# A change to a kernel

A Trainium2 kernel in raw Bass. Each change is traced through the code before it is run; then its result is given, and at the end why.

## The inputs

From the reference program:

~~~python
D_MODEL = 1024
BATCH = 1
SEQ = 256
DEPTH = 2
EPS = 1e-6
D_FF = -(-8 * D_MODEL // (3 * 256)) * 256
POOL_WINDOWS = (2, 4, 8, 16)
POOL_WIDTH = D_MODEL // 2
POOL_GROUP = POOL_WIDTH // len(POOL_WINDOWS)
HGRN_HEADS = 4
HGRN_DK = 128
HGRN_DV = (D_MODEL // 2) // HGRN_HEADS
HGRN_CHUNK = 64
HGRN_KW = HGRN_HEADS * HGRN_DK
HGRN_VW = HGRN_HEADS * HGRN_DV
HYB_IN = POOL_WIDTH + 2 * HGRN_KW + 2 * HGRN_VW
HYB_OUT = POOL_WIDTH + HGRN_VW
DIL_GROUPS = ((128, 1), (512, 4), (2048, 16))
ATT_HEADS_PER_GROUP = 8
ATT_HEAD_DIM = 64
ATT_GROUP_WIDTH = ATT_HEADS_PER_GROUP * ATT_HEAD_DIM
N_ATT_HEADS = len(DIL_GROUPS) * ATT_HEADS_PER_GROUP
ATT_QKV = 3 * len(DIL_GROUPS) * ATT_GROUP_WIDTH
ATT_OUT = ATT_GROUP_WIDTH
REL_BUCKETS = 32
REL_MAX_DIST = 2048
N_HYB = (DEPTH + 1) // 2
N_ATT = DEPTH // 2
HEAD_DIM = 128
BLOCK = 128
GRID_W = 64
NEG_INF = -1e30
RET_HEADS = D_MODEL // 256
RET_DK = 128
RET_DV = 256
RET_CHUNK = 128
RET_THETA = 10000.0
SWA_KV_HEADS = 2
def setup_inputs(seed=0):
    out = dict(first_inputs(seed))
    for name, value in second_inputs(seed + 1).items():
        if name != "x":
            out[name + "_2"] = value
    return out
def setup_inputs(seed=0):
    import zlib
    import numpy as np
    out = dict(_drawn_inputs(seed))
    spreads = {}
    factors = {'ret_norm_2': 4.264,
     'swa_q_norm_2': 8.0,
     'swa_k_norm_2': 8.0,
     'swa_sink_2': 8.0,
     'ax_q_norm_2': 8.0,
     'ax_k_norm_2': 8.0}
    for name, (base, spread) in spreads.items():
        noise = np.random.default_rng([zlib.crc32(name.encode()), seed]).standard_normal(out[name].shape)
        drawn = base * np.exp(spread * noise) if base else spread * noise
        out[name] = __import__('jax').numpy.asarray(drawn.astype(out[name].dtype))
    for name, factor in factors.items():
        out[name] = (out[name] * factor).astype(out[name].dtype)
    return out
~~~

## The kernel

This version passes the check below. Parts that the changes do not touch are left out, as marked.

~~~python
from contextlib import ExitStack
import concourse.bass as bass
from concourse import mybir
F32 = mybir.dt.float32
F32R = mybir.dt.float32r
ALU = mybir.AluOpType
ACT = mybir.ActivationFunctionType
AX = mybir.AxisListType.X
P = 128
S = 256
D = 1024
KD = D // P
EPS = 1e-6
# ... lines 14 to 24 left out
DIL_SCALE = DE ** -0.5
# ... lines 26 to 39 left out
LOADS = _n
HALVES = 2 * LOADS
BLOCK0 = {"hyb_in": 0, "qkv": 5, "even_in": 14, "odd_in": 23}
Y_DONE = [2 * FIRST[_name] for _name in ("ffn0", "qkv", "ffn1", "even_in", "mlp0", "odd_in", "mlp1")] + [HALVES]
# ... lines 44 to 66 left out
def program(nc, t):
    with ExitStack() as ctx:
# ... lines 69 to 74 left out
        ps = ctx.enter_context(nc.psum_tensor("ps", [P, 8, 512], F32))
# ... lines 76 to 81 left out
        hhi, hlo = hboth[:, 0, :, :], hboth[:, 1, :, :]
# ... lines 83 to 89 left out
        stat = sb(ctx, "stat", [P, 16])
        small = sb(ctx, "small", [P, 6, 16])
        diag = sb(ctx, "diag", [P, P])
        with ExitStack() as first:
            ada_ring = sb(first, "ada_ring", [P, 4, D])
            acc_a = sb(first, "acc_a", [P, D])
            scrow = sb(first, "scrow", [P, D])
            gg = sb(first, "gg", [P, 2, D])
            grow = sb(first, "grow", [P, D])
            with ExitStack() as r:
                xn1 = sb(r, "xn1", [P, 2, D])
# ... lines 101 to 128 left out
        with ExitStack() as r:
            xn2 = sb(r, "xn2", [P, 2, D])
# ... lines 131 to 160 left out
        def flat(bank, n=2):
# ... lines 162 to 166 left out
        def unpaired(ap, n=1):
            return ap.rearrange("p (a t i) -> p a i t", a=n, i=2)
        def in_order(ap, n=1):
            return ap.rearrange("p (a i t) -> p a i t", a=n, i=2)
# ... lines 171 to 178 left out
            if b in (12, 13):
                return (6, 1)[b - 12]
            if b < 14:
                return 2 * (b % 3)
            return 4 + 2 * ((b - (14 if b < 23 else 23)) % 2)
        def free_for(b):
            return b - 1 if b > 14 else b - 2
# ... lines 186 to 194 stand in the diff
        TURN_BANKS[3] = TURN_BANKS[1]
        def turned_ps(j, k):
            banks = TURN_BANKS[j]
            second = banks[k] in banks[:k]
            return ps[:, banks[k], second * S:(second + 1) * S]
        def bank_last(j, k):
            return max(i for i in range(KD) if TURN_BANKS[j][i] == TURN_BANKS[j][k])
        def h32_slot(j, k):
            return xn_of(j)[1][:, (k // 2) % 2, (k % 2) * S:(k % 2 + 1) * S]
# ... lines 204 to 208 left out
        def next_halves(j):
            H0 = Y_DONE[j - 1]
            return H0 + 2, H0 + 3
        SCALED = ((0, 1), (1, 4), (4, KD))
# ... lines 213 to 216 left out
        def xn_of(j):
            return (xn1, h321) if j < 4 else (xn2, h322)
# ... lines 219 to 269 left out
        def _(sp):
# ... lines 271 to 323 left out
            sp.dma_start(x[:, :, :], t["x"][0].rearrange("(t p) n -> p t n", p=P)).then_inc(s["x_in"], 16)
# ... lines 325 to 350 left out
            for i, (tt, c) in enumerate(((0, slice(0, 512)), (0, slice(512, D)), (1, slice(0, 512)),
                                         (1, slice(512, 768)), (1, slice(768, D)))):
                sp.wait_ge(s["x_ready"], 4 * 7 + i + 1)
# ... lines 354 to 356 left out
        def _(pool):
# ... lines 358 to 375 left out
            def gain_row(j):
                if j:
                    pool.wait_ge(s["gates_ready"], j)
                pool.dma_start(grow[:, :], row_of(t["norm_post"][j // 2, j % 2], D)).then_inc(s["grow_in"], 16)
# ... lines 380 to 393 left out
            pool.wait_ge(s["x_ready"], 4 * 1)
            bias_row(2)
            pool.wait_ge(s["x_ready"], 4 * 2)
# ... lines 397 to 423 left out
        def _(act):
            A = nc.scalar
            def split(H, it=0):
                if isinstance(it, int) and H >= HALVES:
# ... lines 428 to 431 left out
                if H >= 4:
                    act.wait_ge(s["pe_used"], H - 3 + 12 * it)
                A.copy(whi[:, H % 4, :], raw[:, slot(n), h * HALF:(h + 1) * HALF]).then_inc(s["hi_ready"], 1)
            def evac(b, done, kind, dst, f, tok, it=0, per=0):
                act.wait_ge(s["pe_used"], done + 12 * it)
                pair = pair_of(b)
                if kind == "B":
                    out = f[:, bass.ds(dst + per * it, 4), :].rearrange("p a (i t) -> p a i t", i=2)
                    A.copy(out, unpaired(flat(pair), 4)).then_inc(s["proj_free"], 1)
                elif kind == "A":
                    A.copy(tok[:, :, dst:dst + 512].rearrange("p a (i t) -> p a i t", i=2),
                           unpaired(flat(pair), 2)).then_inc(s["proj_free"], 1)
                else:
                    A.copy(f[:, dst[0]:dst[0] + 2, :].rearrange("p a (i t) -> p a i t", i=2),
                           unpaired(ps[:, pair, :], 2))
                    A.copy(tok[:, :, dst[1]:dst[1] + 256].rearrange("p a (i t) -> p a i t", i=2),
                           unpaired(ps[:, pair + 1, :], 2)) \
# ... lines 449 to 460 left out
            def rsqrt(dst, src, scale, sem_ln, n_ln, sem_r):
                A.activation(dst, src, ACT.Ln, bias=eps[:, 0:1], scale=scale).then_inc(sem_ln, 1)
                act.wait_ge(sem_ln, n_ln)
                A.activation(dst, dst, ACT.Exp, scale=-0.5).then_inc(sem_r, 1)
# ... lines 465 to 467 left out
            eps = small[:, 5, 0:1]
            small_n = [0]
            def square_y(p, i):
                c = slice((i % 2) * 512, (i % 2 + 1) * 512)
                y_ready(act, p, i)
                A.activation(xn_of(p)[0][:, i // 2, c], ps[:, 4 + i, :], ACT.Square,
# ... lines 474 to 486 stand in the diff
                A.activation(dst, half, ACT.Ln, bias=total, scale=1.0 / D).then_inc(s["act_step"], 1)
                act.wait_ge(s["act_step"], small_n[0])
                A.activation(dst, dst, ACT.Exp, scale=-0.5).then_inc(s[sem_root], 1)
            def root_y(p, tt):
                act.wait_ge(s["ssq_y"], 4 * p + 2 * tt + 2)
                root(small[:, 5, 1 + tt:2 + tt], stat[:, 2 * tt + 1:2 * tt + 2], small[:, 5, 5 + tt:6 + tt],
                     "mean_y", 2 * p + tt + 1, "root_y")
            def root_x(j, tt):
                act.wait_ge(s["ssq_x"], 4 * j + 2 * tt + 2)
                root(small[:, 5, 3 + tt:4 + tt], stat[:, 5 + 2 * tt:6 + 2 * tt], small[:, 5, 7 + tt:8 + tt],
                     "mean_x", 2 * j + tt + 1, "root_x")
            def norms(j):
                if j in (1, 2, 3, 4):
# ... lines 500 to 503 left out
                    if j != 3:
                        square_x(j, 0)
                    square_y(j - 1, 3)
                    root_y(j - 1, 1)
                    if j == 3:
                        square_x(j, 0)
                else:
# ... lines 511 to 518 stand in the diff
                    act.wait_ge(s["mod_ready"], KD + j)
                for k in range(KD):
                    if j < 4 and k % 2:
                        act.wait_ge(s["h32_ready"], 4 * (j - 1) + k // 2 + 1)
                        A.copy(hhi[:, k, :], h32_slot(j, k)).then_inc(s["hhi_ready"], 1)
                    elif j < 4:
                        act.wait_ge(s["turned"], 8 * j + bank_last(j, k) + 1)
                        if k >= 4:
                            act.wait_ge(s["hlo_ready"], 8 * j + k - 3)
                        A.activation(h32_slot(j, k), turned_ps(j, k), ACT.Identity, bias=shcol[:, j, k:k + 1],
                                     scale=scol[:, j, k:k + 1])
                        A.activation(hhi[:, k, :], turned_ps(j, k), ACT.Identity, bias=shcol[:, j, k:k + 1],
                                     scale=scol[:, j, k:k + 1]).then_inc(s["hhi_ready"], 1)
                    else:
                        act.wait_ge(s["turned"], 8 * j + bank_last(j, k) + 1)
                        A.activation(hhi[:, k, :], turned_ps(j, k), ACT.Copy,
                                     scale=scol[:, j, k:k + 1]).then_inc(s["hhi_ready"], 1)
                    for H in splits_after(j, k):
                        split(H)
            def swiglu(n, call):
                H0, G = 2 * n, NG1 * call
                def body(g, it=0, before=range(2), after=range(2, 6)):
                    early = isinstance(it, int) and g < 2
                    act.wait_ge(s["pe_used"], H0 + 4 if early and g == 0 else H0 + 6 * g + 2 + 12 * it)
# ... lines 543 to 548 left out
                    if not early:
                        act.wait_ge(s["pe_used"], H0 + 6 * g - 2 + 12 * it)
# ... lines 551 to 564 left out
            def swiglu_summed(n):
# ... lines 566 to 569 left out
                def high(g, it=0):
                    act.wait_ge(s["hid_ready"], G + g + 1 + 2 * it)
                    if not isinstance(it, int) or g >= 2:
                        act.wait_ge(s["pe_used"], H0 + 6 * g - 2 + 12 * it)
# ... lines 574 to 602 left out
            def mlp(n, call, iters):
                H0, G = 2 * n, NG2 * call
                def body(g, it=0, splits=range(4)):
# ... lines 606 to 609 left out
                    if not early:
                        act.wait_ge(s["pe_used"], H0 + 4 * g - 6 + 12 * it)
                    A.activation(hid2[:, g % 3, :], tmp2[:, g % 3, :], ACT.Square).then_inc(s["mhid"], 1)
                    A.activation(hidhi2[:, g % 3, :], tmp2[:, g % 3, :], ACT.Square).then_inc(s["mhid_hi"], 1)
# ... lines 614 to 633 left out
            act.wait_ge(s["ssq_x"], 4)
            A.activation(xn1[:, 1, :], x[:, 1, :], ACT.Copy, scale=small[:, 5, 4:5]).then_inc(s["diag_ready"], 1)
# ... lines 636 to 639 left out
            for k in range(KD):
# ... lines 641 to 646 left out
                if k == 0:
                    act.wait_ge(s["turned"], KD)
# ... lines 649 to 651 left out
                A.activation(h32_slot(0, k), turned_ps(0, k), ACT.Identity, bias=shcol[:, 0, k:k + 1],
                             scale=scol[:, 0, k:k + 1])
                A.activation(hhi[:, k, :], turned_ps(0, k), ACT.Identity, bias=shcol[:, 0, k:k + 1],
                             scale=scol[:, 0, k:k + 1]).then_inc(s["hhi_ready"], 1)
            act.wait_ge(s["lb_step"], 1)
            A.activation(stat[:, 12:16], stat[:, 8:12], ACT.Exp).then_inc(s["lb_act"], 1)
            fl = f1[:, :, :].rearrange("p a b -> p (a b)")
            for b in range(3):
# ... lines 660 to 669 left out
                if b == 1:
                    act.wait_ge(s["proj_free"], 2)
                    A.activation(sq1[:, :, :].rearrange("p a b -> p (a b)"), fl[:, 1024:2048], ACT.Sigmoid,
                                 scale=-1.0).then_inc(s["sig_ready"], 1)
# ... lines 674 to 680 left out
                    for h in range(HL):
                        a = h * S
                        A.activation(bandqk[:, 1024 + a:1024 + a + S], sq1[:, h, :], ACT.Copy,
                                     scale=small[:, 4, 4 + h:5 + h])
# ... lines 685 to 690 left out
            for g in range(4):
                A.activation(y1[:, g, :], ps[:, 6 + g // 2, (g % 2) * S:(g % 2 + 1) * S], ACT.Copy,
                             scale=col("pool_scale", g)).then_inc(s["pool_yc"], 1)
# ... lines 694 to 755 left out
            def dl_exp(p, hd, tt):
                a, n, k = (0, 768, 4 * p + 2 * hd) if tt else (768, 384, 4 * p + 2 * hd + 1)
                act.wait_ge(s["dl_z"], k + 1)
                A.activation(prob2[:, p % 2, hd, a:a + n], prob2[:, p % 2, hd, a:a + n], ACT.Exp, scale=-1.0,
                             bias=small[:, 0, k:k + 1], accum_out=small[:, 1, k:k + 1]).then_inc(s["dl_e"], 1)
# ... lines 761 to 764 left out
            def dl_hi(p):
                act.wait_ge(s["dl_y"], p + 1)
                A.copy(hhi[:, p, :], yd).then_inc(s["dl_yhi"], 1)
# ... lines 768 to 798 left out
            HE, HX = 2 * FIRST["even_in"], 2 * FIRST["even_out"]
# ... lines 800 to 817 left out
            def sw_exp(h):
                act.wait_ge(s["sw_z"], 2 * h + 2)
                for u in range(2):
                    p = prob3[:, h % 3, u * S:(u + 1) * S]
                    A.activation(p, p, ACT.Exp, scale=-1.0, bias=small[:, 0, 2 * h + u:2 * h + u + 1],
                                 accum_out=small[:, 1, 2 * h + u:2 * h + u + 1]).then_inc(s["sw_e"], 1)
# ... lines 824 to 836 left out
            def ret_square(h):
# ... lines 838 to 840 left out
                A.activation(sq3[:, h % 2, :], ps[:, 2, :], ACT.Square).then_inc(s["rt_sq"], 1)
# ... lines 842 to 970 left out
            H0, HO = 2 * FIRST["odd_in"], 2 * FIRST["odd_out"]
# ... lines 972 to 987 left out
            def ax_exp(h):
# ... lines 989 to 991 left out
                for u in range(2):
                    A.activation(prob3[:, h % 3, u * S:(u + 1) * S], ps[:, h % 2, u * S:(u + 1) * S], ACT.Exp,
                                 bias=small[:, 0, 2 * h + u:2 * h + u + 1],
                                 accum_out=small[:, 1, 2 * h + u:2 * h + u + 1]).then_inc(s["ax_e"], 1)
# ... lines 996 to 1005 left out
            act.wait_ge(s["pe_used"], H0 + 2)
# ... lines 1007 to 1035 left out
            act.wait_ge(s["pe_used"], H0 + 12)
# ... lines 1037 to 1046 left out
            A.activation(rs3[:, 0, :], rs3[:, 0, :], ACT.Exp, scale=-0.5).then_inc(s["ax_r"], 1)
# ... lines 1048 to 1073 left out
        def _(dve):
            V = nc.vector
            steps = [0]
            def link(ins):
                steps[0] += 1
                ins.then_inc(s["dve_step"], 1)
                dve.wait_ge(s["dve_step"], steps[0])
            def split(H, it=0):
                if isinstance(it, int) and H >= HALVES:
# ... lines 1083 to 1090 left out
            def gate_items(j, acc, ks):
                for k in ks:
                    l = GATE_ITEMS[j] + k
                    row = ada_landed(l)
                    if k == 0 and j < 2:
                        dve.wait_ge(s[f"wrow_in{j}"], 16)
                        ins = V.scalar_tensor_tensor(out=acc[:, :], in0=row, scalar=sc[:, k:k + 1], in1=gg[:, j, :],
                                                     op0=ALU.mult, op1=ALU.add)
                    elif k == 0:
                        ins = V.tensor_scalar(acc[:, :], row, sc[:, k:k + 1], None, ALU.mult)
                    else:
                        dve.wait_ge(s["ada_step"], l)
                        ins = V.scalar_tensor_tensor(out=acc[:, :], in0=row, scalar=sc[:, k:k + 1], in1=acc[:, :],
                                                     op0=ALU.mult, op1=ALU.add)
                    ins.then_inc(s["ada_step"], 1)
            def weighted_row(row, j, c):
                name, dst, k = ("b_scale", scol, c - KD) if c >= KD else ("b_shift", shcol, c)
                return V.tensor_tensor_reduce(out=row, in0=row, in1=scrow[:, :], scale=1.0, scalar=col(name, 8 * j + k),
                                              op0=ALU.mult, op1=ALU.add, accum_out=dst[:, j, k:k + 1])
# ... lines 1110 to 1117 left out
            def first_chunk(k):
                at = ADA_AT[k]
                dve.wait_ge(raw_in[at % RAW], 16 * (at // RAW + 1))
                weighted_row(raw[:, at % RAW, 0:D], 0, k)
                weighted_row(raw[:, at % RAW, D:], 0, KD + k).then_inc(s["ada_used"], 1)
# ... lines 1123 to 1125 left out
            def first_low(k):
                dve.wait_ge(s["hhi_ready"], k + 1)
                V.tensor_tensor(hlo[:, k, :], h32_slot(0, k), hhi[:, k, :].bitcast(F32), ALU.subtract) \
                    .then_inc(s["hlo_ready"], 1)
            def gate_add(j, bank):
                dve.wait_ge(s["gates_sum"], j + 1)
                dve.wait_ge(s[f"wrow_in{j % 2}"], 16 * (j // 2 + 1))
                V.tensor_tensor(gg[:, j % 2, :], flat(bank), gg[:, j % 2, :], ALU.add).then_inc(s["gate_added"], 1)
# ... lines 1134 to 1144 left out
            r_y, r_x = small[:, 5, 1:3], small[:, 5, 3:5]
            def cols_of(i):
                return slice((i % 2) * 512, (i % 2 + 1) * 512)
            def mean_y(p, tt):
                dve.wait_ge(s["ssq_y"], 4 * p + 2 * tt + 1)
                V.tensor_scalar(small[:, 5, 5 + tt:6 + tt], stat[:, 2 * tt:2 * tt + 1], 1.0 / D, EPS, ALU.mult,
                                ALU.add).then_inc(s["mean_y"], 1)
            def mean_x(j, tt):
                dve.wait_ge(s["ssq_x"], 4 * j + 2 * tt + 1)
                V.tensor_scalar(small[:, 5, 7 + tt:8 + tt], stat[:, 4 + 2 * tt:5 + 2 * tt], 1.0 / D, EPS, ALU.mult,
                                ALU.add).then_inc(s["mean_x"], 1)
            def gate_y(p, i):
                dve.wait_ge(s["ssq_y"], 4 * p + i + 1)
                if i >= 2:
                    dve.wait_ge(s["x_ready"], 4 * p + i - 1)
                V.tensor_tensor(in_order(xn_of(p)[1][:, i % 2, :]), unpaired(ps[:, 4 + i, :]),
                                in_order(gg[:, p % 2, cols_of(i)]), ALU.mult) \
                    .then_inc(s["y_gated"], 1)
            def update_x(p, i):
                tt = i // 2
                dve.wait_ge(s["root_y"], 2 * p + tt + 1)
                dve.wait_ge(s["y_gated"], 4 * p + 2 * tt + 2)
                V.scalar_tensor_tensor(out=x[:, tt, cols_of(i)], in0=xn_of(p)[1][:, i % 2, :],
                                       scalar=r_y[:, tt:tt + 1], in1=x[:, tt, cols_of(i)], op0=ALU.mult,
                                       op1=ALU.add).then_inc(s["x_ready"], 1)
            def add_y(p, i):
                y_ready(dve, p, i)
# ... lines 1172 to 1199 stand in the diff
                    .then_inc(s["xn_ready"], 1)
            def scaled_diag(j, tt):
                dve.wait_ge(s["root_x"], 2 * j + tt + 1)
                V.tensor_scalar(diag[:, :], ident[:, :], r_x[:, tt:tt + 1], None, ALU.mult) \
                    .then_inc(s["diag_ready"], 1)
            def scaled_x1(j):
                dve.wait_ge(s["root_x"], 2 * j + 2)
                for a, b in SCALED:
                    c = slice(a * P, b * P)
                    V.tensor_scalar(xn_of(j)[0][:, 1, c], x[:, 1, c], r_x[:, 1:2], None, ALU.mult) \
                        .then_inc(s["xn_ready"], 1)
            def renew(j):
# ... lines 1212 to 1219 left out
                    update_x(p, 1)
                    gate_y(p, 2)
                    gate_y(p, 3)
                    mean_x(j, 0)
                    update_x(p, 2)
                    update_x(p, 3)
# ... lines 1226 to 1236 stand in the diff
                    mean_x(j, 1)
                if j < 4:
                    scaled_diag(j, 1)
                else:
                    scaled_x1(j)
            def pre(j):
                def shifted(k):
# ... lines 1244 to 1246 left out
                    V.tensor_scalar(h32_slot(j, k), turned_ps(j, k), scol[:, j, k:k + 1], shcol[:, j, k:k + 1],
                                    ALU.mult, ALU.add).then_inc(s["h32_ready"], 1)
                if j < 4:
                    dve.wait_ge(s["mod_ready"], KD + j)
                    shifted(1)
                for k in range(KD):
                    lo = hlo[:, k, :]
                    hi = hhi[:, k, :].bitcast(F32)
                    if j < 4:
                        dve.wait_ge(s["hhi_ready"], 8 * j + k + 1)
                        V.tensor_tensor(lo, h32_slot(j, k), hi, ALU.subtract).then_inc(s["hlo_ready"], 1)
                        if k % 2 == 0 and k + 3 < KD:
                            shifted(k + 3)
                    else:
                        dve.wait_ge(s["hhi_ready"], 8 * j + bank_last(j, k) + 1)
                        V.scalar_tensor_tensor(out=lo, in0=turned_ps(j, k), scalar=scol[:, j, k:k + 1], in1=hi,
# ... lines 1263 to 1272 left out
            def swiglu(n, call, modulations=False):
                H0, G = 2 * n, NG1 * call
# ... lines 1275 to 1284 left out
                def body(g, it=0, before=range(2), after=range(2, 6)):
                    dve.wait_ge(s["gate_ready"], G + g + 1 + 2 * it)
                    V.tensor_tensor(in_order(hid1[:, g % 2, :], 2), unpaired(tmp1[:, g % 2, :], 2),
                                    unpaired(ps[:, 2 * (g % 2) + 1, :], 2), ALU.mult) \
# ... lines 1289 to 1310 left out
            def swiglu_summed(n):
                H0, G = 2 * n, NG1
                def gate_sum(g, it=0):
                    dve.wait_ge(s["pe_used"], H0 + 2 if isinstance(it, int) and g == 0 else H0 + 6 * g + 12 * it)
                    V.tensor_reduce(in_order(tmp1[:, g % 2, :], 2), parts_of(0), AX, ALU.add).then_inc(s["gate_sum"], 1)
                def value_sum(g, it=0):
                    dve.wait_ge(s["pe_used"], H0 + 4 if isinstance(it, int) and g == 0 else H0 + 6 * g + 2 + 12 * it)
                    V.tensor_reduce(in_order(hid1[:, g % 2, :], 2), parts_of(2), AX, ALU.add).then_inc(s["val_sum"], 1)
# ... lines 1319 to 1356 left out
            def mlp(n, call, iters):
                H0, G = 2 * n, NG2 * call
                def up_sum(g, it=0):
                    dve.wait_ge(s["pe_used"], H0 + 2 if isinstance(it, int) and g == 0 else H0 + 4 * g + 12 * it)
# ... lines 1361 to 1387 left out
            V.memset(small[:, 5, :], EPS).then_inc(s["one_ready"], 1)
# ... lines 1389 to 1399 left out
            V.tensor_tensor(stat[:, 8:12], col("lb", 0, 4), col("lb", 0, 4), ALU.subtract).then_inc(s["lb_step"], 1)
# ... lines 1401 to 1421 left out
            V.tensor_scalar(lbt[:, 4:8], lbt[:, 0:4], -1.0, 1.0, ALU.mult, ALU.add).then_inc(s["lb_done"], 1)
# ... lines 1423 to 1488 left out
            for c in range(2):
                dve.wait_ge(s["hyb_hi"], c + 2)
                V.tensor_tensor(hlo[:, 4 + 2 * c:6 + 2 * c, :], y1[:, 4 + 2 * c:6 + 2 * c, :],
                                hhi[:, 4 + 2 * c:6 + 2 * c, :].bitcast(F32), ALU.subtract).then_inc(s["hyb_lo"], 1)
# ... lines 1493 to 1512 left out
            def dl_scores(p, hd):
# ... lines 1514 to 1518 left out
                for tt, a, n in ((1, 0, 768), (0, 768, 384)):
# ... lines 1520 to 1524 left out
                    V.tensor_tensor_reduce(out=out.rearrange("p (g s) -> p g s", g=DG), in0=src, in1=win,
                                           scale=-DIL_SCALE, scalar=3.0e38, op0=ALU.add, op1=ALU.min,
                                           accum_out=small[:, 0, k:k + 1]).then_inc(s["dl_z"], 1)
# ... lines 1528 to 1531 left out
            def dl_rcp(p):
                dve.wait_ge(s["dl_e"], 4 * p + 4)
                V.reciprocal(small[:, 2, 4 * p:4 * p + 4], small[:, 1, 4 * p:4 * p + 4]).then_inc(s["dl_r"], 1)
# ... lines 1535 to 1537 left out
            def dl_lo(p):
                dve.wait_ge(s["dl_yhi"], p + 1)
                V.tensor_tensor(hlo[:, p, :], yd, hhi[:, p, :].bitcast(F32), ALU.subtract).then_inc(s["dl_ylo"], 1)
# ... lines 1541 to 1573 left out
            HE, HX = 2 * FIRST["even_in"], 2 * FIRST["even_out"]
# ... lines 1575 to 1586 left out
            def sw_scores(h):
# ... lines 1588 to 1592 left out
                for u in range(2):
                    win = bass.AP(full.tensor, full.offset + 3 * P - 1 - u * P, [list(full.ap[0]), [-1, S]])
                    V.tensor_tensor_reduce(out=prob3[:, h % 3, u * S:(u + 1) * S], in0=ps[:, h % 2, u * S:(u + 1) * S],
                                           in1=win, scale=-1.0, scalar=nsink[:, h:h + 1], op0=ALU.add, op1=ALU.min,
                                           accum_out=small[:, 0, 2 * h + u:2 * h + u + 1]).then_inc(s["sw_z"], 1)
# ... lines 1598 to 1620 left out
            def ret_rope(u):
# ... lines 1622 to 1631 left out
                V.tensor_tensor(f, c, r, ALU.add).then_inc(s["rp_done"], 1)
# ... lines 1633 to 1767 left out
            for q in range(11, 18):
                split(HX + q)
# ... lines 1770 to 1774 left out
            H0, HO = 2 * FIRST["odd_in"], 2 * FIRST["odd_out"]
# ... lines 1776 to 1780 left out
            def ax_rope(i):
# ... lines 1782 to 1785 left out
                link(V.tensor_tensor(r, ps[:, AX_ROT_BANK[i], :].rearrange("p (a b) -> p a b", a=2),
                                     bcast(rope[:, 1, :], 2), ALU.mult))
                V.tensor_tensor(f, f, r, ALU.add).then_inc(s["ax_roped"], 1)
            def ax_klo(i):
                dve.wait_ge(s["ax_khi"], i + 1)
                c = slice(AX_CHUNKS[i], AX_CHUNKS[i] + 512)
                V.tensor_tensor(f3rl[:, c], f3l[:, c], qkhi[:, i, :].bitcast(F32), ALU.subtract) \
                    .then_inc(s["ax_klo"], 1)
            def ax_max(h):
                dve.wait_ge(s["ax_s"], h + 1)
                V.tensor_reduce(small[:, 0, 2 * h:2 * h + 2], ps[:, h % 2, :].rearrange("p (u s) -> p u s", u=2), AX,
                                ALU.max, negate=True).then_inc(s["ax_z"], 1)
            def ax_divide(h):
                dve.wait_ge(s["ax_e"], 2 * h + 2)
                link(V.reciprocal(small[:, 4, 2 * h:2 * h + 2], small[:, 1, 2 * h:2 * h + 2]))
                for u in range(2):
                    p = prob3[:, h % 3, u * S:(u + 1) * S]
                    ins = V.tensor_scalar(p, p, small[:, 4, 2 * h + u:2 * h + u + 1], None, ALU.mult)
                ins.then_inc(s["ax_pn"], 1)
            def ax_ylo(i):
                dve.wait_ge(s["ax_hi"], i + 1)
                V.tensor_tensor(hlo[:, 2 * i:2 * i + 2, :].rearrange("p a b -> p (a b)"), ps[:, 3, :],
                                hhi[:, 2 * i:2 * i + 2, :].rearrange("p a b -> p (a b)").bitcast(F32),
# ... lines 1809 to 1830 left out
            split(HO)
            ax_divide(1)
            split(HO + 1)
# ... lines 1834 to 1842 left out
            split(HO + 2)
            ax_max(4)
            ax_rope(4)
            split(HO + 3)
# ... lines 1847 to 1850 left out
            split(HO + 4)
            split(HO + 5)
            ax_divide(5)
            ax_max(6)
            split(HO + 6)
            ax_divide(6)
            ax_ylo(2)
            ax_max(7)
            split(HO + 7)
            ax_divide(7)
            split(HO + 8)
            ax_ylo(3)
            split(HO + 9)
# ... lines 1864 to 1874 stand in the diff
                return pe.matmul(out, lhsT, rhs, start=first, stop=last, skip_group_check=True)
            def three(out, stat_hi, stat_lo, mov_hi, mov_lo, first, last):
                mm(out, stat_hi, mov_hi, first, False)
                mm(out, stat_hi, mov_lo, False, False)
                return mm(out, stat_lo, mov_hi, False, last)
            def keep_warm(n, bank):
                for _ in range(n):
                    mm(ps[:, bank, 0:P], ident[:, :], ident[:, :])
# ... lines 1883 to 1898 left out
            def proj_half(kind, pair, H, h, it=0, j=None, parts=(0, 1)):
                wh, wl = half(H, it, 2)
                for kk in parts:
# ... lines 1902 to 1904 left out
                    first, last = k == 0, k == KD - 1
                    if kind in "BM":
                        for ft in range(4 if kind == "B" else 2):
                            c = slice(ft * P, (ft + 1) * P)
                            m = three(ps[:, pair + ft // 2, (ft % 2) * S:(ft % 2 + 1) * S],
                                      wh[:, kk, c], wl[:, kk, c], paired(hhi[:, k, :]), paired(hlo[:, k, :]),
                                      first and ft % 2 == 0, last and ft % 2 == 1)
                    if kind in "AM":
                        for tt in range(2):
                            ts = slice(tt * P, (tt + 1) * P)
                            c = slice(0, 512) if kind == "A" else slice(256, 512)
                            out = ps[:, pair + tt, :] if kind == "A" else \
                                ps[:, pair + 1, tt * S:(tt + 1) * S]
                            m = three(out, hhi[:, k, ts], hlo[:, k, ts], paired(wh[:, kk, c]), paired(wl[:, kk, c]),
                                      first and (kind == "A" or tt == 0), last and (kind == "A" or tt == 1))
                if parts[-1] == 1:
                    m.then_inc(s["pe_used"], 1)
            def up(H0, it, bank, j=None):
                for h in range(2):
# ... lines 1924 to 1926 left out
                    for kk, ft in order:
                        k, c = 4 * h + kk, slice(ft * P, (ft + 1) * P)
                        if j is not None and ft == 0:
                            turned_in(j, k)
                        m = three(ps[:, bank, ft * S:(ft + 1) * S], wh[:, kk, c], wl[:, kk, c], paired(hhi[:, k, :]),
                                  paired(hlo[:, k, :]), k == 0 and ft == 0, k == KD - 1 and ft == 1)
                    m.then_inc(s["pe_used"], 1)
            def up_both(H0, it, bank, j=None):
                for h in range(2):
# ... lines 1936 to 1938 left out
                    for kk, ft in order:
                        k, c = 4 * h + kk, slice(ft * P, (ft + 1) * P)
                        if j is not None and ft == 0:
                            turned_in(j, k)
                        mm(ps[:, bank + ft, 0:S], wl[:, kk, c], paired(hhi[:, k, :]), k == 0, False)
                        m = mm(ps[:, bank + ft, :], wh[:, kk, c], hboth[:, :, k, :].rearrange("p h (i t) -> p h t i", i=2),
                               False, k == KD - 1)
                    m.then_inc(s["pe_used"], 1)
            def down_half(H, it, yhi, ylo, c, first, tokens=(0, 1), last=True):
                wh, wl = half(H, it, 1)
                for tt in tokens:
                    for nh in range(2):
                        ts, ns = slice(tt * P, (tt + 1) * P), slice(nh * 512, (nh + 1) * 512)
                        m = three(ps[:, 4 + 2 * tt + nh, :], yhi[:, c, ts], ylo[:, c, ts],
                                  paired(wh[:, 0, ns]), paired(wl[:, 0, ns]), first, False)
                if last:
                    m.then_inc(s["pe_used"], 1)
            def down(H0, it, yhi, ylo, first=False):
                for c in range(2):
                    down_half(H0 + c, it, yhi, ylo, c, first and c == 0)
            def last_down(H0, yhi, ylo, chunks=2):
                w = [half(H0 + c, 0, 1) for c in range(chunks)]
                for i in range(4):
                    ts, ns = slice((i // 2) * P, (i // 2 + 1) * P), slice((i % 2) * 512, (i % 2 + 1) * 512)
                    for c in range(chunks):
                        wh, wl = w[c]
                        m = three(ps[:, 4 + i, :], yhi[:, c, ts], ylo[:, c, ts], paired(wh[:, 0, ns]),
                                  paired(wl[:, 0, ns]), False, c == chunks - 1)
                        if i == 3:
# ... lines 1968 to 1979 stand in the diff
                        if i == 4:
                            m.then_inc(s["pe_used"], 1)
                    if i < 4:
                        m.then_inc(s["y_bank"], 1)
            def out_proj(name, n, yhi, ylo, at=0, first=True, last=True):
                for c in range(n):
                    H0, hi, lo = 2 * (FIRST[name] + at + c), yhi[:, 2 * c:2 * c + 2, :], ylo[:, 2 * c:2 * c + 2, :]
                    if last and c == n - 1:
                        last_down(H0, hi, lo)
                    else:
                        down(H0, 0, hi, lo, first and c == 0)
            def sum_gate(acc, n, bank, nh):
                m = mm(ps[:, bank + nh, :], ones[:, :], acc[:, n + nh * 512:n + (nh + 1) * 512])
# ... lines 1993 to 1997 left out
            def turn(j, warm=0):
                xn, _ = xn_of(j)
                keep_warm(warm, {1: 1, 2: 1, 3: 1, 4: 0}.get(j, 3))
                if j < 5:
                    pe.wait_ge(s["xn_ready"], j + 1)
                    for k in range(KD):
# ... lines 2004 to 2011 stand in the diff
                    for k in range(KD):
                        mm(turned_ps(j, k)[:, P:S], x[:, 1, k * P:(k + 1) * P], diag[:, :]).then_inc(s["turned"], 1)
# ... lines 2014 to 2022 stand in the diff
            def swiglu(n, call, j):
                H0, G = 2 * n, NG1 * call
                def body(g, it=0, first=False):
                    b = 2 * ((g + 1) % 2)
                    if not (isinstance(it, int) and G + g == 0):
                        pe.wait_ge(s["hid_ready"], G + g + 2 * it)
# ... lines 2029 to 2045 left out
                last_down(H0 + 6 * NG1 - 2, hid_c(hidhi1, (NG1 - 1) % 2), hid_c(hidlo1, (NG1 - 1) % 2))
            def swiglu_summed(n, j):
# ... lines 2048 to 2063 left out
                last_down(H0 + 6 * NG1 - 2, hid_c(hidhi1, (NG1 - 1) % 2), hid_c(hidlo1, (NG1 - 1) % 2))
            def hid_c(t_, g):
                return t_[:, g, :].rearrange("p (c n) -> p c n", c=2)
            def mlp(n, call, j, iters):
                H0, G = 2 * n, NG2 * call
                def body(g, it=0):
                    last = isinstance(it, int) and g == NG2 - 1
                    if not last:
                        if not (isinstance(it, int) and g == 0):
                            pe.wait_ge(s["msum"], G + g + (1, -1, 0)[(g + 1) % 3] + 3 * it)
                        up_both(H0 + 2 + 4 * g, it, UP_BANK[(g + 1) % 3])
# ... lines 2075 to 2081 stand in the diff
                for g in range(3):
                    body(g)
                with pe.Fori(1, iters) as i:
                    for g in range(3):
                        body(g, i)
                for g in range(3 * iters, NG2):
                    body(g)
            def warm_ones(n):
                for _ in range(n):
                    mm(ps[:, 4, 0:P], ones[:, :], ones[:, :])
            def first_tile(k):
                wh, wl = half(k, 0, 2)
                turned_in(0, k)
                for tt in range(2):
                    ts = slice(tt * P, (tt + 1) * P)
                    three(ps[:, tt, :], hhi[:, k, ts], hlo[:, k, ts], paired(wh[:, 0, :]), paired(wl[:, 0, :]),
                          k == 0, k == KD - 1)
                for ft in range(4):
                    c = slice(ft * P, (ft + 1) * P)
                    m = three(ps[:, 2 + ft // 2, (ft % 2) * S:(ft % 2 + 1) * S], wh[:, 1, c], wl[:, 1, c],
                              paired(hhi[:, k, :]), paired(hlo[:, k, :]), k == 0 and ft % 2 == 0,
                              k == KD - 1 and ft % 2 == 1)
                m.then_inc(s["pe_used"], 1)
# ... lines 2105 to 2107 left out
            for g in range(DG):
                mm(ps[0:8, g, 0:VLEN_DIL], vtab[:, 8 * g:8 * g + 8], voh[:, g * VLEN_DIL:(g + 1) * VLEN_DIL]) \
                    .then_inc(s["vec_dil"], 1)
            mm(ps[0:8, 3, :], vtab[:, 24:32], voh[:, 3 * VLEN_DIL:]).then_inc(s["vec_dil"], 1)
            pe.wait_ge(s["dve_step"], ROW_STEP)
            spread = h321[:, :, :].rearrange("p a b -> p (a b)")
            for nh in range(2):
                m = mm(ps[:, 6 + nh, :], ones[:, :], spread[:, nh * 512:(nh + 1) * 512])
# ... lines 2116 to 2118 left out
            for k in range(KD):
                pe.transpose(turned_ps(0, k)[:, 0:P], xn1[:, 0, k * P:(k + 1) * P], ident[:, :])
            pe.wait_ge(s["diag_ready"], 1)
            for k in range(KD):
                pe.transpose(turned_ps(0, k)[:, P:S], xn1[:, 1, k * P:(k + 1) * P], ident[:, :]) \
                    .then_inc(s["turned"], 1)
            pe.wait_ge(s["vec_dil_c"], 4)
            for k in range(KD):
# ... lines 2127 to 2131 left out
            for g in range(4):
                for i in range(2):
                    m = mm(ps[:, 6 + g // 2, (g % 2) * S:(g % 2 + 1) * S], tok1[:, i, g * P:(g + 1) * P],
# ... lines 2135 to 2139 left out
            def level_scores(lv):
# ... lines 2141 to 2155 left out
                for c in range(2 * HL):
                    cs = slice(c * P, (c + 1) * P)
                    m = mm(ps[:, bank + c // 4, (c % 4) * P:(c % 4 + 1) * P], KR[:, cs], (QG if lv else qs)[:, cs])
                m.then_inc(s["hg_scores"], 1)
            for i in range(8):
# ... lines 2161 to 2164 left out
                if i == 0:
                    pe.wait_ge(s["pool_dc"], 1)
                    for g in range(4):
                        m = mm(ps[:, 6 + g // 2, (g % 2) * S:(g % 2 + 1) * S], poolw[:, g, :], pooled[:, g, :])
# ... lines 2169 to 2174 left out
            for h in range(HL):
                m = mm(ps[:, 2, h * P:(h + 1) * P], KR[:, h * S:h * S + P], QG[:, h * S + P:(h + 1) * S])
# ... lines 2177 to 2297 left out
            for i, c in ((0, 0), (1, 0), (0, 1), (1, 1), (2, 0), (2, 1), (3, 0), (3, 1)):
# ... lines 2299 to 2303 left out
                if i == 3:
                    m.then_inc(s["pe_used"], 1)
                elif c == 1:
                    m.then_inc(s["y_bank"], 1)
# ... lines 2308 to 2311 left out
            HE, HX = 2 * FIRST["even_in"], 2 * FIRST["even_out"]
# ... lines 2313 to 2316 left out
            def sw_sums(i):
# ... lines 2318 to 2322 left out
                mm(ps[:, SWA_SSQ_BANK[i], :], ones[:, :], sq3[:, i % 2, :]).then_inc(s["nr_ssq"], 1)
# ... lines 2324 to 2371 left out
            def ret_sums(h):
# ... lines 2373 to 2375 left out
                for c in range(2):
                    m = mm(ps[:, 3, 0:S], ones[:, :], sq3[:, h % 2, c * S:(c + 1) * S], c == 0, c == 1)
                m.then_inc(s["rt_ssq"], 1)
            def even_out(e):
                hi, lo = (yhi3, ylo3) if e < 8 else (hhi, hlo)
# ... lines 2381 to 2384 left out
                down_half(HX + e, 0, hi[:, 2 * c:2 * c + 2, :], lo[:, 2 * c:2 * c + 2, :], e % 2, e == 0)
# ... lines 2386 to 2458 left out
            even_out(2)
            ret_sums(2)
            even_out(3)
            ret_out(3)
            even_out(4)
            ret_sums(3)
# ... lines 2465 to 2471 stand in the diff
            HI, HO = 2 * FIRST["odd_in"], 2 * FIRST["odd_out"]
            def ax_sums(i):
                pe.wait_ge(s["ax_sq"], i + 1)
                mm(ps[:, AX_SSQ_BANK[i], :], ones[:, :], sq3[:, i % 2, :]).then_inc(s["ax_ssq"], 1)
            def ax_rotate(i):
                pe.wait_ge(s["ax_done"], i + 1)
                c = slice(AX_CHUNKS[i], AX_CHUNKS[i] + 512)
                mm(ps[:, AX_ROT_BANK[i], :], rotm[:, :], f3l[:, c]).then_inc(s["ax_rot"], 1)
            def ax_scores(h):
# ... lines 2481 to 2489 left out
                for u in range(2):
                    q = slice((1 - u) * P, (2 - u) * P)
# ... lines 2492 to 2505 left out
            def ax_values(h):
# ... lines 2507 to 2512 left out
                for st in range(2):
                    m = mm(ps[:, 3, (h % 2) * S:(h % 2 + 1) * S], tok3[:, st, a:a + P],
                           pt4[:, h % 2, st * S:(st + 1) * S], st == 0, st == 1)
                m.then_inc(s["ax_o"], 1)
            def ax_out(i, tokens=(0, 1), last=True):
                pe.wait_ge(s["ax_lo"], i // 2 + 1)
                c = 2 * (i // 2)
                down_half(HO + i, 0, hhi[:, c:c + 2, :], hlo[:, c:c + 2, :], i % 2, i == 0, tokens, last)
            pt4 = dist
            def value_part(h, parts):
                wh, wl = half(HI + 10 + h, 0, 4)
                for kk in parts:
                    k = 4 * h + kk
                    for tt in range(2):
                        ts = slice(tt * P, (tt + 1) * P)
                        m = three(ps[:, 7, tt * S:(tt + 1) * S], hhi[:, k, ts], hlo[:, k, ts],
                                  paired(wh[:, kk, :]), paired(wl[:, kk, :]), k == 0 and tt == 0, k == KD - 1 and tt == 1)
                if parts[-1] == 3:
                    m.then_inc(s["pe_used"], 1)
# ... lines 2532 to 2585 left out
            ax_values(5)
            ax_scores(7)
            ax_turn(6)
            ax_out(4)
            ax_values(6)
            ax_turn(7)
            ax_out(5, (0,), False)
# ... lines 2593 to 2599 stand in the diff
    import numpy as np
    f = np.float32
    s_, t_ = np.arange(S)[:, None], np.arange(S)[None, :]
    out = {"ident": np.eye(P, dtype=f)}
    band = np.zeros((P, 2, 4, S), f)
    for g, win in enumerate((2, 4, 8, 16)):
        m = ((s_ <= t_) & (s_ > t_ - win)) / np.minimum(t_ + 1, win) - (s_ == t_)
# ... lines 2607 to 2652 left out
def layout(v):
# ... lines 2654 to 2657 left out
    b = np.asarray(v["ada_b"]).reshape(4, 3, D)
# ... lines 2659 to 2668 left out
    ada = np.asarray(v["ada_w"]).reshape(4, D, 3 * D)[:, :, 0:2 * D]
# ... lines 2670 to 2674 left out
def kernel(**inputs):
# ... lines 2676 to 2685 left out
    t["out"] = nc.dram_tensor("out", (1, S, D), F32, kind="ExternalOutput").ap()
# ... lines 2687 to 2691 left out
~~~

## The check

Each version is built for the chip and then run in the instruction-level simulator with its race detector on. The run must end, and the outputs must be finite and agree with the reference within bounds. A version can fail by a data race, a semaphore race, a deadlock, NaN or inf, wrong values, a read of memory that it has not written, or a refusal by the build. The simulator fills memory that was never written with NaN and refuses most reads of bytes that still belong to an earlier tile.

## Change 1, to the kernel above

~~~diff
--- before.py
+++ after.py
@@ -186,9 +186,11 @@
         SWA_SSQ_BANK = (0, 0, 1, 2, 2)
         def y_ready(eng, p, i):
             if i < 3:
-                eng.wait_ge(s["y_bank"], 3 * p + i + 1)
+                eng.wait_ge(s["y_bank"], 3 * p + max(0, p - 4) + i + 1)
             else:
                 eng.wait_ge(s["pe_used"], Y_DONE[p])
+        def last_banks(p):
+            return (4, 5) if p == 5 else (0, 1)
         TURN_BANKS = {0: (4, 5, 4, 5, 6, 7, 6, 7), 2: (0, 1, 0, 1, 6, 7, 6, 7),
                       4: (6, 7, 0, 0, 1, 1, 2, 3), 5: (4, 5, 6, 6, 7, 7, 3, 2)}
         TURN_BANKS.update({1: (2, 3, 4, 5, 4, 5, 6, 7), 2: (4, 1, 0, 1, 0, 7, 6, 7), 6: TURN_BANKS[4], 7: TURN_BANKS[5]})
@@ -474,13 +476,13 @@
                              accum_out=stat[:, i:i + 1]).then_inc(s["ssq_y"], 1)
             def square_x(j, i):
                 c = slice((i % 2) * 512, (i % 2 + 1) * 512)
-                if j > 4 and i == 3:
-                    c = slice(512, 768)
-                    act.wait_ge(s["x_half"], j - 4)
-                else:
-                    act.wait_ge(s["x_ready"], 4 * (j - 1) + i + 1) if j else act.wait_ge(s["x_in"], 16)
+                act.wait_ge(s["x_ready"], 4 * (j - 1) + i + 1) if j else act.wait_ge(s["x_in"], 16)
                 A.activation(xn_of(j)[0][:, i // 2, c], x[:, i // 2, c], ACT.Square,
                              accum_out=stat[:, 4 + i:5 + i]).then_inc(s["ssq_x"], 1)
+            def square_most(j):
+                act.wait_ge(s["x_half"], 2 * (j - 4))
+                A.activation(xn_of(j)[0][:, 1, 0:768], x[:, 1, 0:768], ACT.Square,
+                             accum_out=stat[:, 7:8]).then_inc(s["ssq_x"], 2)
             def root(dst, half, total, sem_mean, n, sem_root):
                 act.wait_ge(s[sem_mean], n)
                 small_n[0] += 1
@@ -511,8 +513,11 @@
                     square_x(j, 0)
                 square_x(j, 1)
                 root_x(j, 0)
-                square_x(j, 2)
-                square_x(j, 3)
+                if j > 4:
+                    square_most(j)
+                else:
+                    square_x(j, 2)
+                    square_x(j, 3)
                 root_x(j, 1)
             def pre(j):
                 if j < 4:
@@ -1172,28 +1177,24 @@
                 V.tensor_tensor(in_order(x[:, i // 2, cols_of(i)]), in_order(x[:, i // 2, cols_of(i)]),
                                 unpaired(ps[:, 4 + i, :]), ALU.add) \
                     .then_inc(s["x_ready"], 1)
-            def add_half(p, i):
-                y_ready(dve, p, 3)
-                c = slice(512 + i * S, 512 + (i + 1) * S)
-                V.tensor_tensor(x[:, 1, c], x[:, 1, c], unpaired(ps[:, 7, :])[:, 0, i, :], ALU.add) \
-                    .then_inc(s["x_ready" if i else "x_half"], 1)
             def total_x(j):
-                dve.wait_ge(s["ssq_x"], 4 * j + 3)
-                link(V.tensor_scalar(stat[:, 8:9], stat[:, 6:7], 1.0 / D, EPS, ALU.mult, ALU.add))
                 dve.wait_ge(s["x_ready"], 4 * j)
                 V.tensor_tensor_reduce(out=xn_of(j)[0][:, 1, 768:D], in0=x[:, 1, 768:D], in1=x[:, 1, 768:D],
-                                       scale=1.0 / D, scalar=stat[:, 8:9], op0=ALU.mult, op1=ALU.add,
+                                       scale=1.0 / D, scalar=small[:, 5, 0:1], op0=ALU.mult, op1=ALU.add,
                                        accum_out=small[:, 5, 8:9]).then_inc(s["mean_x"], 1)
-            def last_half(i):
-                dve.wait_ge(s["x_half"], 4)
-                y_ready(dve, 7, 3) if i else dve.wait_ge(s["y_bank"], 25)
-                c = slice(512 + i * S, 512 + (i + 1) * S)
-                V.tensor_tensor(in_order(x[:, 1, c]), in_order(x[:, 1, c]), unpaired(ps[:, i, 0:S]), ALU.add) \
-                    .then_inc(s["x_ready"], 1)
-            def first_of_last():
-                dve.wait_ge(s["pe_used"], HALVES - 2)
+            def first_of_last(p):
+                dve.wait_ge(s["pe_used"], Y_DONE[p] - 2)
                 V.tensor_tensor(in_order(x[:, 1, 512:D]), in_order(x[:, 1, 512:D]), unpaired(ps[:, 7, :]), ALU.add) \
                     .then_inc(s["x_half"], 1)
+            def last_half(p, i):
+                if i:
+                    y_ready(dve, p, 3)
+                else:
+                    dve.wait_ge(s["x_half"], 2 * p - 7)
+                    dve.wait_ge(s["y_bank"], 4 * p)
+                c = slice(512 + i * S, 512 + (i + 1) * S)
+                V.tensor_tensor(in_order(x[:, 1, c]), in_order(x[:, 1, c]), unpaired(ps[:, last_banks(p)[i], 0:S]),
+                                ALU.add).then_inc(s["x_ready" if i or p == 7 else "x_half"], 1)
             def scaled_x(j):
                 dve.wait_ge(s["root_x"], 2 * j + 1)
                 V.tensor_scalar(xn_of(j)[0][:, 0, :], x[:, 0, :], r_x[:, 0:1], None, ALU.mult) \
@@ -1226,11 +1227,12 @@
                 else:
                     add_y(p, 0)
                     add_y(p, 1)
+                    first_of_last(p)
                     mean_x(j, 0)
                     add_y(p, 2)
                     scaled_diag(j, 0)
-                    add_half(p, 0)
-                    add_half(p, 1)
+                    last_half(p, 0)
+                    last_half(p, 1)
                     total_x(j)
                 if j < 5:
                     scaled_x(j)
@@ -1864,11 +1866,11 @@
             renew(7)
             pre(7)
             mlp(FIRST["mlp1"], 1, 4)
-            first_of_last()
+            first_of_last(7)
             for i in range(3):
                 add_y(7, i)
             for i in range(2):
-                last_half(i)
+                last_half(7, i)
         @block.tensor
         def _(pe):
             def mm(out, lhsT, rhs, first=True, last=True):
@@ -1968,12 +1970,14 @@
                             m.then_inc(s["pe_used"], 1)
                     if i < 3:
                         m.then_inc(s["y_bank"], 1)
-            def very_last_down(H0, yhi, ylo):
+            def halved_last_down(p, H0, yhi, ylo):
                 w = [half(H0 + c, 0, 1) for c in range(2)]
                 for i in range(5):
                     ts = slice((i // 2) * P, (i // 2 + 1) * P) if i < 3 else slice(P, S)
                     ns = slice((i % 2) * 512, (i % 2 + 1) * 512) if i < 3 else slice(512 + (i - 3) * S, 512 + (i - 2) * S)
-                    out = ps[:, 4 + i, :] if i < 3 else ps[:, i - 3, 0:S]
+                    out = ps[:, 4 + i, :] if i < 3 else ps[:, last_banks(p)[i - 3], 0:S]
+                    if i == 3 and p == 5:
+                        pe.wait_ge(s["x_ready"], 4 * p + 2)
                     for c in range(2):
                         m = three(out, yhi[:, c, ts], ylo[:, c, ts], paired(w[c][0][:, 0, ns]),
                                   paired(w[c][1][:, 0, ns]), i >= 3 and c == 0, c == 1)
@@ -2004,8 +2008,7 @@
                         pe.transpose(turned_ps(j, k)[:, 0:P], xn[:, 0, k * P:(k + 1) * P], ident[:, :])
                 else:
                     pe.wait_ge(s["diag_ready"], j)
-                    late = [k for k in range(KD) if TURN_BANKS[j][k] == 7]
-                    for k in [k for k in range(KD) if k not in late]:
+                    for k in range(KD):
                         mm(turned_ps(j, k)[:, 0:P], x[:, 0, k * P:(k + 1) * P], diag[:, :])
                 if j < 4:
                     pe.wait_ge(s["diag_ready"], j + 1)
@@ -2014,9 +2017,6 @@
                 else:
                     for i, (a, b) in enumerate(SCALED):
                         pe.wait_ge(s["xn_ready"], 6 + 3 * (j - 4) + i)
-                        if j > 4 and i == 1:
-                            for k in late:
-                                mm(turned_ps(j, k)[:, 0:P], x[:, 0, k * P:(k + 1) * P], diag[:, :])
                         for k in range(a, b):
                             pe.transpose(turned_ps(j, k)[:, P:S], xn[:, 1, k * P:(k + 1) * P], ident[:, :]) \
                                 .then_inc(s["turned"], 1)
@@ -2075,7 +2075,7 @@
                     pe.wait_ge(s["mhid_lo"], G + g + 1 + 3 * it)
                     hi, lo = hid_c(hidhi2, g % 3), hid_c(hidlo2, g % 3)
                     if last:
-                        (very_last_down if call else last_down)(H0 + 2 + 4 * g, hi, lo)
+                        halved_last_down(7 if call else 5, H0 + 2 + 4 * g, hi, lo)
                     else:
                         down(H0 + 4 + 4 * g, it, hi, lo, isinstance(it, int) and g == 0)
                 up_both(H0, 0, UP_BANK[0], j)
@@ -2465,7 +2465,7 @@
             for e in range(5, 14):
                 even_out(e)
             pe.wait_ge(s["rt_lo"], 4)
-            last_down(HX + 14, hhi[:, 6:8, :], hlo[:, 6:8, :])
+            halved_last_down(4, HX + 14, hhi[:, 6:8, :], hlo[:, 6:8, :])
             turn(5, 1)
             mlp(FIRST["mlp0"], 0, 5, 4)
             turn(6, 1)
@@ -2593,7 +2593,7 @@
             ax_values(7)
             ax_out(5, (1,))
             pe.wait_ge(s["ax_lo"], 4)
-            last_down(HO + 6, hhi[:, 6:8, :], hlo[:, 6:8, :])
+            halved_last_down(6, HO + 6, hhi[:, 6:8, :], hlo[:, 6:8, :])
             turn(7, 1)
             mlp(FIRST["mlp1"], 1, 7, 4)
 def constants():
~~~

### Trace

1. The hunks in order.
   - `y_ready`: the `y_bank` target gains `max(0, p - 4)`; `last_banks(p)` is new, (4, 5) for p = 5 and (0, 1) otherwise.
   - `square_x` loses its `x_half` branch. `square_most(j)` squares x[:, 1, 0:768] into stat[:, 7:8], waits on `x_half`, and adds 2 to `ssq_x`.
   - `norms`: `square_most` stands in for two squares when j > 4.
   - DVE: `add_half` goes; `total_x` loses its `ssq_x` wait and takes small[:, 5, 0:1]; `first_of_last(p)` and `last_half(p, i)` now take p.
   - `renew`: calls for p = 4, 5, 6; the tail passes 7.
   - PE: `halved_last_down(p, ...)` serves p = 4 to 7, with an `x_ready` wait for p = 5.
   - `turn`: the `late` handling of bank 7 goes.
   - Three call sites.

2. `y_bank` counts. `last_down` adds 3 (`if i < 3`); the halved form adds 4 (`if i < 4`). After p = 0..3 the count is 12. For p = 4 the increments reach 13..16, and `add_y(4, 0)` waits 12 + 0 + 1 = 13; `last_half(4, 0)` waits `4 * p` = 16. For p = 5 they are 17..20: add_y(5, 0) waits 15 + 1 + 1 = 17, the half waits 20. For p = 6: 21..24 against 18 + 2 + 1 = 21 and 24. For p = 7: 25..28 against 21 + 3 + 1 = 25 and 28. All agree.

3. `x_half` counts. For p = 4..6, `first_of_last` adds 1 and `last_half(p, 0)` adds 1; for p = 7 only the first does. Values after `first_of_last` are 1, 3, 5, 7, which equals `2 * p - 7`. `square_most(j)` waits 2, 4, 6 for j = 5, 6, 7, which is the value after `last_half(p, 0)`. Closed.

4. `x_ready` counts. p = 4..6: three `add_y` plus `last_half(p, 1)` make 4, so `total_x`'s wait for 4j holds. p = 7: three plus two make 5, matching the five output DMAs at `4 * 7 + i + 1`, whose fourth is columns 512:768. Closed.

5. `pe_used` and bank 7. `first_of_last(p)` waits `Y_DONE[p] - 2`. For p = 4 that is all halves before HX + 14; the last two halves never write bank 7, because i = 3, 4 go to `last_banks`. So bank 7 holds the earlier chunks complete, and the new banks hold the last two chunks for columns 512:768 and 768:1024. In p = 6 the last increment before is that of `ax_out(5, (1,))`, which follows the token-0 part. In the loop, `if i == 4: m.then_inc(s["pe_used"], 1)` sits inside the c loop, so two increments remain. The sum is complete.

6. Is x[:, 1, 0:512] written before `square_most` reads it? The wait is only on `x_half`; `add_y(p, 2)` stands ahead of `last_half(p, 0)` on DVE. The Trainium skill says the VectorE queue is strict FIFO. The existing kernel already lets a later increment vouch for an earlier write: the uncounted `A.activation(h32_slot(j, k), ...)` before the counted hhi activation, read by DVE after `hhi_ready`. Also `last_half(p, 0)` comes after `first_of_last` with an explicit wait, so columns 512:768 are chained. `last_half(p, 1)` writes 768:1024 while ACT squares 0:768: disjoint.

7. Norm arithmetic. `root_x(j, 1)` uses half = stat[:, 7:8], total = small[:, 5, 8:9]. `total_x` now yields sum of columns 768:1024 over D plus the scalar. small[:, 5, 0:1] comes from `V.memset(small[:, 5, :], EPS)` and is the `eps` that ACT uses; the printed writes to row 5 go to columns 1 to 8. So Ln receives (sum over 768)/D + (sum over 256)/D + EPS. Correct. `mean_x` still adds 1, and `ssq_x` is 4j + 4 after 1 + 1 + 2. The removed `ssq_x` wait protected stat[:, 6:7], no longer read there. Scratch columns 0:768 (ACT) and 768:1024 (DVE) of xn2 do not overlap, and earlier PE reads of xn2 are behind `pe_used` Y_DONE.

8. `then_inc(s["ssq_x"], 2)` on an ACTIVATE. The skill overview states compute semaphores step by 1; the printed lines contain no other compute step of 2. The method takes a value, and no wait needs the intermediate 4j + 3 any more. Whether the builder objects is not shown; this stays a small risk.

9. Banks written by the halved form. p = 4: banks 0 and 1 last served earlier heads; `pe.wait_ge(s["rt_lo"], 4)` follows the finished retention chain, though the retention scores' own lines are left out. p = 6: score banks 0 and 1 are read by `ax_max` and `ax_exp`; `ax_divide(7)` waits `ax_e` 16, and `ax_lo` 4 comes after the values of head 7. p = 5: banks 4 and 5 still hold y; `pe.wait_ge(s["x_ready"], 22)` stands before i = 3, and 22 is reached by `add_y(5, 1)`. Each new bank's first matmul carries `i >= 3 and c == 0` as start, clearing that bank's bits only.

10. Does that wait form a cycle? `add_y(5, 0)` and `add_y(5, 1)` need `y_bank` 17 and 18, issued at i = 0 and 1. They precede `first_of_last(5)` on DVE. A DVE split ahead of `renew(6)` would matter only if it needed the last two `pe_used` steps, that is a half of at least H0next + 2; `next_halves` reserves exactly those (`H0 + 2, H0 + 3`) for the following phase. The mlp's own split lines are left out, so nothing printed makes a cycle.

11. Turn without `late`. For j = 5 and 7, TURN_BANKS is (4, 5, 6, 6, 7, 7, 3, 2), disjoint from (0, 1). For j = 6 it is (6, 7, 0, 0, 1, 1, 2, 3), disjoint from (4, 5). Bank 7 is read by `first_of_last`, now ahead of `scaled_diag(j, 0)`, whose `diag_ready` the PE awaits; bank 6 is read by `add_y(p, 2)` ahead of it as well. Warm matmuls go to bank 3. Transposes of tile 1 still wait `xn_ready`, and `bank_last` still gates the readers. The next phase's writes to `last_banks` follow `xn_ready`, which follows `last_half` on DVE.

12. Layout. `paired` on a 256-wide slice and `unpaired(ps[:, bank, 0:S])` match what p = 7 already did, while `first_of_last` keeps the 512 pairing of bank 7. Each pairing is undone over its own width.

13. Weighing. No count disagrees and no bank is shared by unordered engines on the printed lines. The riskiest new access is PE overwriting banks 4 and 5 in p = 5, closed by the `x_ready` wait for 22; after it come the step of 2 on an ACT semaphore and the reuse of banks 0 and 1 in p = 4, whose earlier readers are partly left out. The forecast is that the version passes.

Verdict before the run: it passes the check (chance of passing: 86 in 100).

### Result

The version passed the check.

## Why change 1 passed

A near version failed with a data race:

~~~text
PsumBankConflict: PSUM bank conflict (core 0): DVE READ(ps) and the earlier PE WRITE(ps) both use PSUM bank 0, partitions 0-31, and nothing orders them: the earlier instruction is PE instruction #5079 and engine DVE is only synchronized with PE instructions through #5073.
Prior Instruction I-9512 :  PE Matmult out=[dt.float32@ps_set:[[4096, 128], [1, 256]]] in=[dt.float32r@whi_set+3584:[[4096, 128], [1, 128], [128, 2]], dt.float32r@hboth_set+3968:[[4096, 128], [1, 128]]] start_tensor_calc=False stop_tensor_calc=True tile_size=(128, 128) tile_position=(0, 0)  update:S[y_bank]++1
[cut]
~~~

From that version to this one:

~~~diff
--- before.py
+++ after.py
@@ -1192,5 +1192,5 @@
                 else:
                     dve.wait_ge(s["x_half"], 2 * p - 7)
-                    dve.wait_ge(s["y_bank"], 4 * p - 3)
+                    dve.wait_ge(s["y_bank"], 4 * p)
                 c = slice(512 + i * S, 512 + (i + 1) * S)
                 V.tensor_tensor(in_order(x[:, 1, c]), in_order(x[:, 1, c]), unpaired(ps[:, last_banks(p)[i], 0:S]),
~~~

The likeliest break is `last_half(p, 0)` reading its `last_banks` bank before the PE has closed it. `halved_last_down` adds 4 to `y_bank` for each of p = 4 to 7, on top of 12 from p = 0 to 3, so i = 3 brings the count to `4 * p`: 16, 20, 24, 28. The passing `dve.wait_ge(s["y_bank"], 4 * p)` waits for exactly that.

The near version waited for `4 * p - 3`, the step of i = 0. The strongest earlier wait on DVE is `add_y(p, 2)`, for 4p - 1, the end of i = 2.

The message fits: DVE knows PE through #5073, and the bank 0 writer is #5079. The gap of six matmuls is i = 3: two chunks of `three`. #5079 carries `update:S[y_bank]++1` and `stop_tensor_calc=True`. Its stationary operand comes from `hboth`, so the call is the one for p = 4 or p = 6, likely p = 4, the first; the message names neither.

The rule comes from the message and the PSUM skill page: a PE write and a DVE read of one bank and quadrant must be ordered. For p = 5, `pe.wait_ge(s["x_ready"], 4 * p + 2)` keeps PE off banks 4 and 5 until both are read.

On a chip. No chip run of this version is shown, and a pass in the simulator leaves that open.

The trace in hindsight. The forecast was right. Step 2 decided it: recounting four `y_bank` steps per halved call gives 16, 20, 24, 28, the values `last_half` waits for.

Step 7 is false in "earlier PE reads of xn2 are behind `pe_used` Y_DONE". Only `total_x` is behind it, through `x_ready`; `square_most` waits on `x_half`, which follows `pe_used` at `Y_DONE[p] - 2` and `y_bank` at `4 * p`.

Step 9 left the p = 4 bank readers to unprinted lines, and step 10 guessed at unprinted splits. The pass settles both for the simulator, and settles that the build takes the `ssq_x` step of 2, step 8's doubt.

To carry over. When a variant that signals one extra finished bank spreads to more calls, recount the cumulative semaphore value at every consumer, and check that each wait names the step of the very bank it reads.
